# A change to a kernel

A Trainium2 kernel in Tile. Each change is traced through the code before it is run; then its result is given, and at the end why.

## The inputs

From the reference program:

~~~python
D_MODEL = 1024
BATCH = 1
SEQ = 256
DEPTH = 2
D_MIX = D_MODEL
HEAD_DIM = 64
RET_HEADS = 4
RET_WIDTH = RET_HEADS * HEAD_DIM
RET_CHUNK = 128
ROPE_BASE = 10000.0
NSA_HEADS = 8
NSA_KV_HEADS = 2
NSA_GROUP = NSA_HEADS // NSA_KV_HEADS
NSA_WIDTH = NSA_HEADS * HEAD_DIM
NSA_KV_WIDTH = NSA_KV_HEADS * HEAD_DIM
CMP_LEN = 32
CMP_STRIDE = 16
SEL_LEN = 64
N_SELECT = 16
WINDOW = 512
NSA_QBLOCK = 64
N_BRANCH = 3
FORCE_SCORE = 1.0e4
LRU_WIDTH = D_MIX - RET_WIDTH - NSA_WIDTH
LRU_BLOCKS = 4
LRU_BLOCK_DIM = LRU_WIDTH // LRU_BLOCKS
CONV_WIDTH = 4
LRU_C = 8.0
DEEPNORM_ALPHA = (2.0 * DEPTH) ** 0.25
DEEPNORM_BETA = (8.0 * DEPTH) ** -0.25
LN_EPS = 1e-5
IN_SIZES = (RET_WIDTH,) * 4 + (NSA_WIDTH,) + (NSA_KV_WIDTH,) * 6 + (NSA_WIDTH, NSA_HEADS * N_BRANCH, LRU_WIDTH, LRU_WIDTH)
D_IN = sum(IN_SIZES)
IN_SPLIT_POINTS = tuple(int(v) for v in np.cumsum(IN_SIZES)[:-1])
N_MIXERS = 2
DSW_GROUPS = ((128, 1), (512, 4), (2048, 16))
DSW_N_GROUPS = len(DSW_GROUPS)
def setup_inputs(seed=0):
    out = dict(first_inputs(seed))
    for name, value in second_inputs(seed + 1).items():
        if name != "x":
            out[name + "_2"] = value
    return out
def setup_inputs(seed=0):
    import zlib
    import numpy as np
    out = dict(_drawn_inputs(seed))
    spreads = {}
    factors = {'nsa_cmp_pos': 4.6,
     'lru_conv_b': 4.727,
     'lru_b_a': 8.0,
     'lru_b_x': 8.0,
     'norm_mix_2': 6.167,
     'norm_ffn_2': 3.516,
     'a_q_gain_2': 8.0,
     'a_k_gain_2': 8.0,
     'b_q_gain_2': 8.0,
     'b_k_gain_2': 8.0}
    for name, (base, spread) in spreads.items():
        noise = np.random.default_rng([zlib.crc32(name.encode()), seed]).standard_normal(out[name].shape)
        drawn = base * np.exp(spread * noise) if base else spread * noise
        out[name] = __import__('jax').numpy.asarray(drawn.astype(out[name].dtype))
    for name, factor in factors.items():
        out[name] = (out[name] * factor).astype(out[name].dtype)
    return out
~~~

## The kernel

This version passes the check below. Parts that the changes do not touch are left out, as marked.

~~~python
import math
from contextlib import ExitStack
import numpy as np
import concourse.bass as bass
import concourse.tile as tile
from concourse import mybir
F32 = mybir.dt.float32
F32R = mybir.dt.float32r
AF = mybir.ActivationFunctionType
OP = mybir.AluOpType
AX = mybir.AxisListType
S, D, DEPTH, DFF = 256, 1024, 2, 4096
ALPHA = (2.0 * DEPTH) ** 0.25
LN_EPS, RMS_EPS = 1e-5, 1e-6
NEG = -1e30
BIG = 3.0e38
NSA_C0 = 1024
REL_BUCKETS, REL_MAX = 32, 2048
def _pair(c0):
    return np.concatenate([np.r_[c0 + 64 * r:c0 + 64 * r + 64, c0 + 64 * (4 + r):c0 + 64 * (4 + r) + 64]
                           for r in range(4)])
def _chunks():
    r8 = list(range(8))
    halves = (r8[:4], r8[4:])
    ng, nq = _pair(2304), _pair(1024)
# ... lines 26 to 64 left out
CHUNKS = _chunks()
# ... lines 66 to 69 left out
W_TOTAL = _o
T_COS, T_SIN, T_NSIN = 0, 64, 128
T_VT, T_CM, T_DEC, T_MASK, T_BD = 192, 240, 272, 1296, 1552
T_N = 1560
P_POS, P_CW, P_CB, P_BA, P_BX, P_LAM, P_GAIN, P_G = 0, 128, 144, 148, 152, 156, 160, 164
P_N = 196
def _wrow(name, l, r):
    if name == "w_out" and 2 <= r < 6:
        return _pair(256)[(r - 2) * 128:(r - 1) * 128]
    return np.arange(r * 128, r * 128 + 128)
def _pack_weights(inp):
    w = np.empty(W_TOTAL, np.float32)
    for k, (a, l, rows, cols) in CHUNKS.items():
        off, nk, n = OFFS[k]
        m = 64 * nk * n
        for i in range(2):
            r = np.stack([_wrow(a, l, x) for x in rows[i * nk // 2:(i + 1) * nk // 2]], axis=1)
            w[off + i * m:off + i * m + m] = np.asarray(inp[a])[l][r.reshape(-1)][:, cols].reshape(-1)
    return w
# ... lines 89 to 116 left out
def _bucket(dist):
    n = np.maximum(dist, 0)
    nf = np.maximum(n, 1).astype(np.float32)
    half = REL_BUCKETS // 2
    large = half + (np.log(nf / np.float32(half)) / np.float32(math.log(REL_MAX / half))
                    * np.float32(REL_BUCKETS - half)).astype(np.int32)
    return np.where(n < half, n, np.minimum(large, REL_BUCKETS - 1))
def _onehot():
    m = np.arange(256)
    parts = [(2 * (127 - m) + 1, 1, 128), (2 * (127 - m), 1, 128), (2 * (127 - m) - 1, 1, 128),
             (2 * (127 - m), 4, 512), (2 * (127 - m), 16, 2048), (255 - np.arange(384), 1, 2048)]
    cols = []
    for d, dilation, window in parts:
        o = np.zeros((33, len(d)), np.float32)
        ok = (d >= 0) & (d <= window) & (d % dilation == 0)
        o[np.where(ok, _bucket(d), 32), np.arange(len(d))] = 1.0
        cols.append(o)
    return np.concatenate(cols, axis=1)
# ... lines 135 to 178 left out
    def __init__(self, halves, per, n):
        self.halves, self.per, self.n = halves, per, n
    def of(self, k, part):
        i, j = divmod(k, self.per)
        return self.halves[i][part][:, j * self.n:(j + 1) * self.n]
    def h(self, k):
        return self.of(k, 0)
    def l(self, k):
        return self.of(k, 1)
BANKS = {"acc": 2, "o": 1, "s": 3, "t": 2}
OUT_TAGS = ('acc', 'acc', 'o', 't')
EARLY = (0,)
HYB = [
    ("s A1.0 A1.1 turn.1 turn.0 ksw tab A3.0 A3.1 kvc cmp nq0 A2.0 lx A2.1 nq1 br.1 br.0 ret brt.1 brt.0 "
     "conv1 retn conv0 a2.1 rett a3.0 a1.1 ng0 lg a0.1 a3.1 lru ng1 O0.0 y1 a2.0 a1.0 y3 a0.0 y2 O1.0 O2.0 "
     "x O0.1 [ O3.0 S0 O2.1 O1.1 R0.0 O3.1 R0.1 ] S1 R1.0 R1.1"),
    ("A1.0 A3.0 A1.1 kvc nq1 nq0 A3.1 A2.0 turn.0 A2.1 turn.1 cmp ret retn ksw br.0 br.1 brt.0 a3.0 a0.0 "
     "brt.1 a2.0 rett a0.1 [ ng0 ] a1.0 a1.1 lx conv1 conv0 lg lru y2 a2.1 ng1 a3.1 O0.0 O2.0 y3 O3.0 y1 "
     "O1.0 O2.1 x S0 O1.1 O0.1 R0.0 O3.1 S1 R0.1 R1.0 R1.1")]
DSW = ("k0.0 b0 q0.0 b1 b3 q0.1 k0.1 q1.0 v0.0 v0.1 k1.0 k1.1 b2 q1.1 q3.0 q3.1 q2.0 v1.0 v1.1 q2.1 a0.1 "
    "k2.0 a0.0 a1.1 v2.0 k2.1 k3.0 k3.1 a1.0 v2.1 a2.0 v3.0 a2.1 v3.1 a3.0 a3.1 O0.0 [ O1.0 O1.1 R0.1 "
    "R0.0 O0.1 R1.0 R1.1 ]")
MOBA = ("b0 b1 q1.0 q0.0 q1.1 v1 a1.0.0 q0.1 v0 a1.0.1 a1.1.1 b2 q2.0 a0.1.1 a1.1.0 a0.0.0 a0.1.0 q2.1 a0.0.1 "
    "q3.0 v2 a2.0.1 a2.0.0 q3.1 b3 v3 a2.1.0 a3.1.0 a2.1.1 O0.0 a3.0.0 a3.0.1 O2.0 O1.0 O3.0 a3.1.1 R0.0 "
    "O2.1 O1.1 O3.1 O0.1 [ R0.1 R1.0 ] R1.1")
FFN = " ".join(["E r U1 U2"] + [f"D{c}.0 D{c}.1" + (f" U{c + 3}" if c < 13 else "") for c in range(14)]
               + ["D14.0 D15.0 [ D14.1 R0.0 D15.1 R0.1 ] R1.0 R1.1"])
FFN = [FFN, FFN]
TLSIM = True
APART = (False, True)
LN_ACT = (False, False)
W_BUFS = 8
R_BUFS = 3
WARM = 48
E2_BUFS = 5
Y_BUFS = 4
QT_BUFS = 4
V_BUFS = 3
PR_BUFS = 4
PT_BUFS = 3
PR2_BUFS = 5
PT2_BUFS = 5
LONG_BUFS = 4
def body(ctx, tc, a, out, stop=None):
    nc = tc.nc
    V, A, T, G = nc.vector, nc.scalar, nc.tensor, nc.gpsimd
    wts = a["wts"]
    cst = ctx.enter_context(tc.tile_pool(name="cst", bufs=1))
    wp = ctx.enter_context(tc.tile_pool(name="wp", bufs=3))
    ap_ = ctx.enter_context(tc.tile_pool(name="act", bufs=1))
    sp = ctx.enter_context(tc.tile_pool(name="small", bufs=3))
    ctx1 = ctx.enter_context(ExitStack())
    one = ctx1.enter_context(tc.tile_pool(name="block1", bufs=1))
    ps = ctx.enter_context(tc.tile_pool(name="ps", bufs=4, space=bass.MemoryType.PSUM))
    dr = ctx.enter_context(tc.tile_pool(name="dr", bufs=1, space=bass.MemoryType.DRAM))
    def e2(name="e2"):
        return ap_.tile([128, 512], F32, name=name, tag="e2", bufs=E2_BUFS)
    def bank(tag, name):
        return ps.tile([128, 512], F32, name=name, tag=tag, bufs=BANKS[tag])
    def small(n, name):
        return sp.tile([128, n], F32, name=name, tag=name)
    def load_half(key, i, pieces=1):
        off, nk, n = OFFS[key]
        m = nk // 2 * n
        h = wp.tile([128, 1024], F32R, name="wh", tag="wh", bufs=W_BUFS)
        l = wp.tile([128, 1024], F32R, name="wl", tag="wl", bufs=W_BUFS)
        rt = wp.tile([128, 1024], F32, name="wr", tag="wr", bufs=R_BUFS)
        w = m // pieces
        for c in range(0, m, w):
            raw = rt[:, c:c + w]
            nc.sync.dma_start(raw, bass.AP(tensor=wts.tensor, offset=wts.offset + off + i * 128 * m + c,
                                           ap=[[m, 128], [1, w]]))
            split(h[:, c:c + w], l[:, c:c + w], raw)
        return h, l
    def load(key):
        off, nk, n = OFFS[key]
        return Chunk([load_half(key, i) for i in range(2)], nk // 2, n)
    def mm3(o, sh, sl, mh, ml, start, stop):
        T.matmul(o, sh, mh, start=start, stop=False)
        T.matmul(o, sh, ml, start=False, stop=False)
        T.matmul(o, sl, mh, start=False, stop=stop)
    def new_xT():
        return (ap_.tile([128, 8, S], F32R, name="xh", tag="xh"), ap_.tile([128, 8, S], F32R, name="xl", tag="xl"))
    def split(h, l, src):
        A.activation(h, src, AF.Copy)
        V.tensor_tensor(l, src, h.bitcast(F32), op=OP.subtract)
    zero = cst.tile([128, 128], mybir.dt.bfloat16, name="zero")
# ... lines 266 to 277 left out
    ident = cst.tile([128, 128], F32, name="ident")
    tab = one.tile([128, T_N], F32, name="tab")
    par = cst.tile([128, P_N], F32, name="par")
# ... lines 281 to 283 left out
    xn = [cst.tile([128, D], F32, name=f"xn{t}") for t in range(2)]
    rel = cst.tile([33, 24], F32, name="rel")
    mask = tab[:, T_MASK:T_MASK + 256]
    nhalf = cst.tile([128, 16], F32, name="nhalf")
    G.memset(nhalf, -0.5)
    bias_d = dr.tile([8, 1280], F32, name="bias_d")
    bias_m = dr.tile([16, 384], F32, name="bias_m")
    sp4 = cst.tile([128, 4], F32, name="sp4")
    nsp4 = cst.tile([128, 4], F32, name="nsp4")
    hb = cst.tile([128, 8], F32, name="hb")
    gains = cst.tile([128, 2], F32, name="gains")
    def behind(dst, src):
        G.tensor_copy(dst[:1, :1], src[:1, :1])
    def tables(src):
        behind(tab[:, T_DEC:], src)
        nc.sync.dma_start(tab[:, T_DEC:], a["tab"][:, 128 + T_DEC:])
    def setup():
        lam = par[:, P_LAM:P_LAM + 4]
        V.tensor_scalar(hb, par[:, P_BA:P_BA + 8], 0.5, None, op0=OP.mult)
        nlam, e, z, z2, s_ = (small(4, n) for n in ("nlam", "lame", "lamz", "lamz2", "lams"))
        V.tensor_scalar(nlam, lam, -1.0, None, op0=OP.mult)
        V.tensor_tensor(e, lam, nlam, op=OP.min)
        A.activation(e, e, AF.Exp)
        V.tensor_scalar(z, e, 2.0, None, op0=OP.add)
        V.reciprocal(z, z)
        V.tensor_tensor(z, z, e, op=OP.mult)
        V.tensor_tensor(z2, z, z, op=OP.mult)
# ... lines 311 to 314 left out
        V.tensor_tensor(s_, s_, z, op=OP.mult)
        V.tensor_scalar(nlam, nlam, 0.0, 4.0, op0=OP.max, op1=OP.mult)
        V.scalar_tensor_tensor(sp4, s_, 8.0, nlam, op0=OP.mult, op1=OP.add)
# ... lines 318 to 322 left out
    def biases(_):
        nc.sync.dma_start(rel, a["rel"])
        for c, n, h, m, dst in ((0, 512, 0, 8, bias_d[:, :512]), (512, 256, 0, 8, bias_d[:, 512:768]),
# ... lines 326 to 333 left out
            nc.sync.dma_start(dst, b_sb[:m, :n])
    def bias_rows(dst, src, row):
        n, w = dst.shape[1:]
        step = src.shape[1] if w == 256 else 256
        src = src[row:row + 1, :]
        for b in range(4):
            nc.sync.dma_start(dst[32 * b:32 * b + 32],
                              bass.AP(tensor=src.tensor, offset=src.offset + 96 - 32 * b,
                                      ap=[[1, 32], [step, n], [1, w]]))
        V.stream_shuffle(dst, dst, [31 - i for i in range(32)])
    def a_proj(chunks, out_, t, parity=False):
        ks = [(c, k) for c in chunks for k in range(2 * c.per)]
        q = slice(t, S, 2) if parity else slice(t * 128, t * 128 + 128)
        for i, (c, k) in enumerate(ks):
            mm3(out_, xh[:, i, q], xl[:, i, q], c.h(k), c.l(k), i == 0, i == len(ks) - 1)
    def b_proj(c, j, o):
        for k in range(8):
            q = slice(j * 128, j * 128 + 128)
            T.matmul(o, c.h(k)[:, q], xh[:, k], start=k == 0, stop=False)
            T.matmul(o, c.h(k)[:, q], xl[:, k], start=False, stop=False)
            T.matmul(o, c.l(k)[:, q], xh[:, k], start=False, stop=k == 7)
    def b_pair(key, name):
        c = load(key)
        o = bank("acc", name)
        for j in range(2):
            b_proj(c, j, o[:, j * 256:(j + 1) * 256])
        return o
    def rpow(o, v, n):
        G.tensor_tensor(o, v, nhalf[:, :n], op=OP.pow)
    def new_y():
        return (ap_.tile([128, 2, S], F32R, name="yh", tag="yh", bufs=Y_BUFS),
                ap_.tile([128, 2, S], F32R, name="yl", tag="yl", bufs=Y_BUFS))
    def accumulators():
        x = [bank(t, "o") for t in OUT_TAGS]
        return [x[:2], x[2:]]
    def out_steps(keys, ys):
# ... lines 370 to 385 left out
        return os_, {f"O{i}.{t}": (lambda i=i, t=t: part(i, t)) for i in range(n) for t in range(2)}
    def run(steps, order):
        with ExitStack() as s:
            for x in order.split():
                if x == "[":
                    s.enter_context(tc.manual_schedule(engines={T.engine}))
                elif x == "]":
                    s.close()
                else:
                    steps.pop(x)()
        assert not steps, steps
    def softmax_unit(scores, width, adds, gate=None, apart=False):
        ng = len(adds)
        pr = pool.tile([128, 512], F32, name="pr", tag="pr", bufs=PR_BUFS if pool is one else PR2_BUFS)
        nm, dn = small(4, "anm"), small(4, "adn")
        groups = [slice(i * width, i * width + width) for i in range(ng)]
        c, i, s0, s, row = 0, 0, 0, None, None
        for q, *ops, n in scores:
            if s is None or (apart and q.base_partition() != row):
                s, s0, row = bank("s", "as"), c, q.base_partition()
            if len(ops) == 1:
                T.matmul(s[:, c - s0:c - s0 + n], q, ops[0], start=True, stop=True)
            else:
                mm3(s[:, c - s0:c - s0 + n], q, *ops, True, True)
            c += n
            while i < ng and groups[i].stop <= c:
                x, y, m = pr[:, groups[i]], s[:, groups[i].start - s0:groups[i].stop - s0], adds[i]
                if len(m.shape) == 3:
                    x, y = (z.rearrange("p (b c) -> p b c", b=2) for z in (x, y))
                V.tensor_tensor_reduce(x, y, m, -1.0, BIG, OP.add, OP.min, nm[:, i:i + 1])
                i += 1
        for i, g in enumerate(groups):
            A.activation(pr[:, g], pr[:, g], AF.Exp, scale=-1.0, bias=nm[:, i:i + 1], accum_out=dn[:, i:i + 1])
        V.reciprocal(dn[:, :ng], dn[:, :ng])
        if gate is not None:
            V.tensor_tensor(dn[:, :ng], dn[:, :ng], gate, op=OP.mult)
        for i, g in enumerate(groups):
            V.tensor_scalar(pr[:, g], pr[:, g], dn[:, i:i + 1], None, op0=OP.mult)
        pt = pool.tile([128, 512], F32, name="pt", tag="pt", bufs=PT_BUFS if pool is one else PT2_BUFS)
        tp = bank("t", "atp")
        for j in range(0, c, 128):
            T.transpose(tp[:, j:j + 128], pr[:, j:j + 128], ident)
        A.activation(pt[:, :c], tp[:, :c], AF.Copy)
        return pt
    pool = one
    def hybrid(l, nxt, before):
        nonlocal xh, xl
        ys = [new_y() for _ in range(4)]
        qkT = one.tile([128, 4, S], F32, name="qkT", tag="qkT", bufs=1)
        qh, ql = (one.tile([128, 4, S], F32R, name=n, tag=n, bufs=1) for n in ("qh", "ql"))
        kh, kl = (one.tile([128, 2, S], F32R, name=n, tag=n, bufs=1) for n in ("kh", "kl"))
        v = one.tile([128, 2, 256], F32, name="nv", tag="nv", bufs=1)
        rv = one.tile([128, 2, 256], F32, name="rv", tag="rv", bufs=1)
        rg, vcb, *att = (one.tile([128, 2, S], F32, name=n, tag="long", bufs=LONG_BUFS)
                         for n in ("rg", "vcb", "att", "att"))
        vcb = vcb.rearrange("p k s -> p (k s)")
        pcT = one.tile([128, S], F32, name="pcT", tag="pcT", bufs=1)
        kch, kcl = (one.tile([128, 32], F32R, name=n, tag=n, bufs=1) for n in ("kch", "kcl"))
        mem, w, gate = {}, {}, [None] * 2
        if l == 0:
            w["A1"] = first
        def proj(n, t, cols):
            if n not in w:
                w[n] = [load((n, l, i)) for i in (0, 1)]
            o = bank("acc", n + "o")
            a_proj(w[n], o[:, :cols], t)
            return o
# ... lines 453 to 464 left out
        def turned(t):
            t1 = mem.pop(("rot", t))
            tp = bank("t", "rtp")
            for j in range(4):
                T.transpose(tp[:, j * 128:(j + 1) * 128], t1[:, j * 128:(j + 1) * 128], ident)
            A.activation(qkT[:, :, t * 128:t * 128 + 128], tp.rearrange("p (j s) -> p j s", j=4), AF.Copy)
        def ret_values(t):
            o = proj("A2", t, 512)
            A.activation(rv[:, t], o[:, :256], AF.Copy)
            A.activation(rg[:, t], o[:, 256:], AF.Tanh, scale=0.5)
            V.scalar_tensor_tensor(rg[:, t], rg[:, t], 1.0, o[:, 256:], op0=OP.add, op1=OP.mult)
        def nsa_values(t):
            o = proj("A3", t, 280)
            A.activation(v[:, t], o[:, :256], AF.Copy)
            g = gate[t] = small(24, "gate")
            A.activation(g, o[:, 256:280], AF.Tanh, scale=0.5)
            V.scalar_tensor_tensor(g, g, 1.0, tab[:, T_VT + 24 * t:T_VT + 24 * t + 24], op0=OP.add, op1=OP.mult)
        def cmp_rows():
            cw = mem["cw"] = []
            for kv in range(2):
                cw.append(one.tile([128, 1024], F32, name="cw", tag="big", bufs=2))
# ... lines 486 to 489 left out
            for j in range(2):
                t2 = e2("t2")
                pos = par[:, P_POS + 64 * l + 32 * j:P_POS + 64 * l + 32 * j + 32].rearrange("p (b c) -> p b c", b=2)
                for g in range(2):
                    ks = o[g * 64:g * 64 + 64, j * 256:(j + 1) * 256]
                    for b in range(2):
                        src = bass.AP(tensor=ks.tensor, offset=ks.offset + b, ap=[ks.ap[0], [2, 16], [16, 15]])
                        V.tensor_tensor(t2[b * 64:b * 64 + 64, :480].rearrange("p (c g n) -> p c g n", g=2, n=15)[:, :, g],
                                        src, pos[g * 64:g * 64 + 64, b, :, None].to_broadcast([64, 16, 15]), op=OP.add)
                t2s.append(t2)
        def keys():
            o = b_pair(("B", l, "ksw"), "ksw")
            split(*(x.rearrange("p b s -> p (b s)") for x in (kh, kl)), o)
        def queries(i):
            o = b_pair(("B", l, f"nq{i}"), "nq")
            hi, lo = (x[:, 2 * i:2 * i + 2].rearrange("p j s -> p (j s)") for x in (qh, ql))
            A.activation(hi, o, AF.Copy, scale=0.125)
            V.scalar_tensor_tensor(lo, o, 0.125, hi.bitcast(F32), op0=OP.mult, op1=OP.subtract)
        def ret_sums():
# ... lines 509 to 536 left out
        def ret_turned():
            yn = mem.pop("yn")
            ytp = bank("t", "ytp")
            for t in range(2):
                for j in range(2):
                    T.transpose(ytp[:, j * 256 + t * 128:j * 256 + t * 128 + 128],
                                yn[:, t * 256 + j * 128:t * 256 + j * 128 + 128], ident)
            split(ys[0][0], ys[0][1], ytp.rearrange("p (k s) -> p k s", k=2))
        def compress():
# ... lines 546 to 548 left out
                for kv in range(2):
                    T.matmul(cps[kv * 64:kv * 64 + 64, :30], cw[kv][:, i * 64:i * 64 + 64],
                             t2s[kv][:, i * 30:(i + 1) * 30], start=i == 0, stop=i == 15)
            vcT = one.tile([64, 128], F32, name="vcT", tag="vcT", bufs=1)
            kcb = one.tile([128, 32], F32, name="kcb", tag="kcb", bufs=1)
            G.memset(kcb, 0.0)
            G.memset(vcT, 0.0)
            V.tensor_copy(kcb[:64, 0:15], cps[:64, 0:15])
            V.tensor_copy(kcb[64:, 16:31], cps[:64, 15:30])
# ... lines 558 to 564 left out
        def branch(t):
# ... lines 566 to 569 left out
            pc = mem["pc", t] = one.tile([128, 8, 16], F32, name="pc", tag="pc", bufs=2)
# ... lines 571 to 582 left out
        def branch_turned(t):
            pc = mem.pop(("pc", t))
            pcp = bank("t", "pcp")
            T.transpose(pcp[:, :128], pc.rearrange("p h n -> p (h n)"), ident)
            A.activation(pcT[:, t * 128:t * 128 + 128], pcp[:, :128], AF.Copy)
        def attention(r, t):
            n = 128 * (t + 1)
            q = slice(t * 128, t * 128 + 128)
            hs = range(2)
            sg = [tuple(x[64 * g:64 * g + 64, r, q] for x in (qh, ql))
                  + tuple(x[64 * g:64 * g + 64, :, :n] for x in (kh, kl)) + (2 * n,) for g in hs]
            m = mask[:, 256 - n:]
            if t == 0:
                gt = gate[0].rearrange("p (g r b) -> p g r b", g=2, r=4)[:, :, r, 1:]
                pt = softmax_unit(sg, n, [m] * 4, gt, APART[0])
                pts = [pt[:, :256], pt[:, 256:512]]
            else:
                pts = [softmax_unit(sg[g:g + 1], n, [m] * 2, gate[1][:, 3 * (4 * g + r) + 1:3 * (4 * g + r) + 3])
                       for g in hs]
            op = bank("o", "nop")
            T.matmul(op[:, :128], vcb[:, r * 128:(r + 1) * 128], pcT[:, q], start=True, stop=False)
            for b in range(2):
                for j in range(t + 1):
# ... lines 606 to 610 left out
        def lru_rows():
            bdw = mem["bdw"] = one.tile([128, 512], F32, name="bdw", tag="long", bufs=LONG_BUFS)
            nc.sync.dma_start(bdw, a["bd"][:, l * 512:l * 512 + 512])
            o = b_pair(("B", l, "lx"), "lx")
            lxp = mem["lxp"] = one.tile([128, 2, 260], F32, name="lxp", tag="lxp", bufs=1)
            G.memset(lxp[:, :, :4], 0.0)
            A.activation(lxp[:, :, 4:], o.rearrange("p (j s) -> p j s", j=2), AF.Copy)
            mem["xc"], mem["la"], mem["lt"], mem["li"] = (
                one.tile([128, 512], F32, name=n, tag="lru", bufs=4) for n in ("xc", "la", "lt", "li"))
# ... lines 620 to 638 left out
        def lru():
            xc, la, lt, li = (mem[n] for n in ("xc", "la", "lt", "li"))
            a2 = e2("a2")
            A.activation(a2, la, AF.Square)
            V.scalar_tensor_tensor(lt, a2, 1.0, lt, op0=OP.add, op1=OP.mult)
            A.activation(lt, lt, AF.Sqrt, scale=0.25)
            V.scalar_tensor_tensor(li, li, 1.0, xc, op0=OP.add, op1=OP.mult)
            V.tensor_tensor(li, li, lt, op=OP.mult)
            for j in range(2):
                q = slice(j * 256, j * 256 + 256)
                V.tensor_tensor_scan(lt[:, q], la[:, q], li[:, q], 0.0, op0=OP.mult, op1=OP.add)
        def silu2(n):
            o = b_pair(("B", l, n), n)
            th = mem[n] = one.tile([128, 512], F32, name=n + "t", tag="gt", bufs=3)
            A.activation(th, o, AF.Tanh, scale=0.5)
            V.scalar_tensor_tensor(th, th, 1.0, o, op0=OP.add, op1=OP.mult)
        def gated(n, i):
            th, (yh, yl) = mem.pop(n), (x.rearrange("p k s -> p (k s)") for x in ys[i])
            if i == 1:
                V.scalar_tensor_tensor(th, mem["lt"], 0.5, th, op0=OP.mult, op1=OP.mult)
            else:
                V.tensor_tensor(th, th, att[i - 2].rearrange("p k s -> p (k s)"), op=OP.mult)
            split(yh, yl, th)
        def stats(t):
            if not gb:
                for nme in ("lng", "lnb"):
                    gb.append(one.tile([128, 1024], F32, name="lngb", tag="big", bufs=2))
# ... lines 666 to 689 left out
            mem["norm", t] = nm, rs, sub
        def norm(t, hf):
            q = halves[hf]
            nm, rs, sub = mem["norm", t]
            V.scalar_tensor_tensor(xn[t][:, q], xn[t][:, q], nm, gb[0][:, q], op0=sub, op1=OP.mult)
            V.scalar_tensor_tensor(xn[t][:, q], xn[t][:, q], rs, gb[1][:, q], op0=OP.mult, op1=OP.add)
            transposed(xT, t, hf, nxt)
        halves = [slice(hf * 512, hf * 512 + 512) for hf in range(2)]
        gb, xT = [], []
        os_, steps = out_steps([("O", l, i) for i in range(4)], ys)
        for t in range(2):
# ... lines 701 to 706 left out
            for r in range(4):
                steps[f"a{r}.{t}"] = lambda r=r, t=t: attention(r, t)
        steps |= {"kvc": cmp_rows, "ksw": keys, "ret": ret_sums, "retn": ret_norm, "rett": ret_turned,
                  "cmp": compress, "lx": lru_rows, "lru": lru, "lg": lambda: silu2("lg"),
                  "y1": lambda: gated("lg", 1), "x": lambda: before(att[0][:, 0])}
        if l == 0:
            steps |= {"tab": lambda: tables(kh.bitcast(F32)[:, 0]), "s": setup}
        run(steps, HYB[l])
        xh, xl = xT
    def transposed(xT, t, hf, gi):
        tp = bank("s", "xtp")
        for j in range(4):
            c = hf * 512 + j * 128
            T.transpose(tp[:, j * 128:j * 128 + 128], xn[t][:, c:c + 128], ident)
        h, l = (x[:, 4 * hf:4 * hf + 4, t * 128:t * 128 + 128] for x in xT)
        tv = tp.rearrange("p (j s) -> p j s", j=4)
        if gi is None:
            return split(h, l, tv)
        g = [par[:, P_G + 8 * gi + 4 * hf + j:P_G + 8 * gi + 4 * hf + j + 1] for j in range(4)]
        for j in range(4):
            A.activation(h[:, j], tv[:, j], AF.Copy, scale=g[j])
        for j in range(4):
            V.scalar_tensor_tensor(l[:, j], tv[:, j], g[j], h[:, j].bitcast(F32), op0=OP.mult, op1=OP.subtract)
    def rms(name):
        out_ = []
        for t in range(2):
            sq, ss, r = e2("sq"), small(2, name + "s"), small(1, name)
            for hf in range(2):
                A.activation(sq, xn[t][:, hf * 512:hf * 512 + 512], AF.Square, accum_out=ss[:, hf:hf + 1])
            V.tensor_tensor(r, ss[:, 0:1], ss[:, 1:2], op=OP.add)
            V.tensor_scalar(r, r, 1.0 / D, RMS_EPS, op0=OP.mult, op1=OP.add)
            rpow(r, r, 1)
            out_.append(r)
        return out_
    def head_norm(src, n, r, r2, name):
        ms, sq, o = small(n, name + "ms"), e2("qsq"), e2("qn")
        by = "p (h d) -> p h d"
        A.activation(o[:, :n * 64], src, AF.Copy)
        src = o[:, :n * 64]
        A.activation(sq[:, :n * 64], src, AF.Square)
        V.tensor_reduce(ms, sq[:, :n * 64].rearrange(by, d=64), axis=AX.X, op=OP.add)
        V.tensor_scalar(ms, ms, r2, RMS_EPS, op0=OP.mult, op1=OP.add)
        rpow(ms, ms, n)
        V.tensor_scalar(ms, ms, r, None, op0=OP.mult)
        V.tensor_tensor(o[:, :n * 64].rearrange(by, d=64), src.rearrange(by, d=64),
                        ms[:, :, None].to_broadcast([128, n, 64]), op=OP.mult)
        return o
    def squares(r, name):
        out_ = []
        for t in range(2):
            r2 = small(1, name)
            V.tensor_scalar(r2, r[t], r[t], 1.0 / 64, op0=OP.mult, op1=OP.mult)
            out_.append(r2)
        return out_
    def values(pairs, yh, yl):
        op = bank("o", "aop")
        n = len(pairs[0])
        for i in range(n):
            for hd in range(2):
                T.matmul(op[64 * hd:64 * hd + 64, :128], pairs[hd][i][0], pairs[hd][i][1], start=i == 0, stop=i == n - 1)
        split(yh, yl, op[:, :128])
    def residual_steps(os_, scale, gi):
        xT = []
        def add(t, hf):
            if gi is not None and not xT:
                xT.extend(new_xT())
# ... lines 773 to 782 left out
    def dsw(r, gi):
        nonlocal xh, xl
        ro = []
        def deviations():
            if not ro:
                o = bank("t", "ro")
                for t in range(2):
                    for u in range(2):
                        T.matmul(o[64 * t:64 * t + 64, u:u + 1], ident[:, u::2], r[t], start=True, stop=True)
                rp = small(2, "rp")
                A.activation(rp, o[:, :2], AF.Copy)
                ro.extend([rp[:, 0:1], rp[:, 1:2]])
            return ro
        r2 = squares(r, "r2")
        ys = [new_y() for _ in range(2)]
        mem = {}
        def biased(s):
            mem["b", s] = bias = pool.tile([128, 10, 128], F32, name="bias", tag="bias", bufs=2)
            bias_rows(bias, bias_d, 2 * s)
        def proj(n, s, t):
            if t == 0:
                mem["w", n, s] = [load(("d" + n, s, j)) for j in (0, 1)]
                mem[n, s] = (pool.tile([128, 2, 384], F32, name="dv", tag="v", bufs=V_BUFS) if n == "v" else
                             pool.tile([128, 4, S], F32, name=f"d{n}T", tag="qT", bufs=QT_BUFS))
            o = bank("acc", "d" + n)[:, :384]
            a_proj(mem["w", n, s], o, t, n == "v")
            dst = mem[n, s]
            if n == "v":
                return A.activation(dst[:, t], o, AF.Copy, scale=deviations()[t])
            x = head_norm(o, 6, r[t], r2[t], "d")
            tp = bank("t", "dtp")
            for j in range(3):
                T.transpose(tp[:, j * 128:j * 128 + 128], x[:, j * 128:j * 128 + 128], ident)
            A.activation(dst.rearrange("p g (u s) -> p g u s", u=2)[:, :3, :, t * 64:t * 64 + 64],
                         tp[:, :384].rearrange("p (j i u) -> p j u i", j=3, u=2),
                         AF.Copy, scale=gains[:, 0:1] if n == "q" else 1.0)
        def attend(s, t):
            bias, qT, kT, v = (mem[x, s] for x in "bqkv")
            yh, yl = ys[s // 2]
            q = slice(t * 128, t * 128 + 128)
            pairs = []
            for hd in range(2):
                b = slice(64 * hd, 64 * hd + 64)
                x = bias[:, 5 * hd:5 * hd + 5].rearrange("p b c -> p (b c)")
                x = bass.AP(tensor=x.tensor, offset=x.offset + 128 * (1 - t), ap=[x.ap[0], [256 + 128 * t, 2], [1, 256]])
                pt = softmax_unit([(qT[b, 0, q], kT[b, 0], 256), (qT[b, 1, q], kT[b, 1, q], 128),
                                   (qT[b, 2, q], kT[b, 2, q], 128)], 512, [x])
                pairs.append([(v[:, u, 128 * g + 64 * hd:128 * g + 64 * hd + 64], pt[:, 128 * j:128 * j + 128])
                              for j, (u, g) in enumerate(((0, 0), (1, 0), (t, 1), (t, 2)))])
            values(pairs, yh[:, s % 2, t::2], yl[:, s % 2, t::2])
        os_, steps = out_steps([("do", j) for j in range(2)], ys)
        for s in range(4):
            steps[f"b{s}"] = lambda s=s: biased(s)
            for t in range(2):
                steps |= {f"{n}{s}.{t}": lambda n=n, s=s, t=t: proj(n, s, t) for n in "qkv"}
                steps[f"a{s}.{t}"] = lambda s=s, t=t: attend(s, t)
        xT, more = residual_steps(os_, None, gi)
        run(steps | more, DSW)
        if xT:
            xh, xl = xT
    def moba(r, gi):
# ... lines 844 to 846 left out
        mem = {}
        def biased(s):
            mem["b", s] = bias = pool.tile([128, 4, 256], F32, name="mbias", tag="bias", bufs=2)
            bias_rows(bias, bias_m, 4 * s)
        def proj(s, t):
            if t == 0:
                mem["w", s] = [load(("mqk", s, j)) for j in (0, 1)]
                mem["q", s] = pool.tile([128, 4, S], F32, name="mqT", tag="qT", bufs=QT_BUFS)
            o = bank("acc", "mqk")
            a_proj(mem["w", s], o, t)
            qT = mem["q", s]
            x = head_norm(o, 8, r[t], r2[t], "m")
            tp = bank("t", "mtp")
            for j in range(4):
                T.transpose(tp[:, j * 128:j * 128 + 128], x[:, j * 128:j * 128 + 128], ident)
            tv = tp.rearrange("p (j s) -> p j s", j=4)
            q = slice(t * 128, t * 128 + 128)
            A.activation(qT[:, 0:2, q], tv[:, 0:2], AF.Copy, scale=gains[:, 1:2])
            A.activation(qT[:, 2:4, q], tv[:, 2:4], AF.Copy)
        def mv(s):
            v = mem["v", s] = pool.tile([128, 2, 384], F32, name="mv", tag="v", bufs=V_BUFS)
            c = load(("mv", s))
            o = bank("acc", "mv")
            for t in range(2):
                a_proj([c], o[:, t * 256:t * 256 + 256], t)
                A.activation(v[:, t, :256], o[:, t * 256:t * 256 + 256], AF.Copy, scale=r[t])
        def attend(s, p, t):
            bias, qT, v = (mem[x, s] for x in "bqv")
            yh, yl = ys[s]
            n = 128 * (t + 1)
            q = slice(t * 128, t * 128 + 128)
            pt = softmax_unit([(qT[64 * hd:64 * hd + 64, p, q], qT[64 * hd:64 * hd + 64, 2 + p, :n], n)
                               for hd in range(2)], n, [bias[:, 2 * p + hd, 256 - n:] for hd in range(2)],
                              None, APART[1])
            pairs = [[(v[:, j, 128 * p + 64 * hd:128 * p + 64 * hd + 64],
                       pt[:, hd * n + j * 128:hd * n + j * 128 + 128]) for j in range(t + 1)]
                     for hd in range(2)]
            values(pairs, yh[:, p, q], yl[:, p, q])
        os_, steps = out_steps([("mo", j) for j in range(4)], ys)
# ... lines 886 to 895 left out
    def ffn(i, gi):
        nonlocal xh, xl
        os_ = accumulators()
        hid, w2 = {}, {}
        def up(c):
            w = load(("f1", i, c))
            yh, yl = hid[c] = new_y()
            o = bank("s", "f1")
            for j in range(2):
                b_proj(w, j, o[:, j * 256:j * 256 + 256])
            z = e2("fz")
            A.activation(z, o, AF.Relu)
            V.tensor_tensor(z, z, z, op=OP.mult)
            split(yh.rearrange("p k s -> p (k s)"), yl.rearrange("p k s -> p (k s)"), z)
        def up_early(cs):
            ws = [load(("f1", i, c)) for c in cs]
            for c in cs:
                hid[c] = new_y()
            for t in range(2):
                q = slice(t * 128, t * 128 + 128)
                for c, w in zip(cs, ws):
                    o = bank("s", "f1")
                    a_proj([w], o[:, :256], t)
                    z = e2("fz")
                    A.activation(z[:, :256], o[:, :256], AF.Relu)
                    V.tensor_tensor(z[:, :256], z[:, :256], z[:, :256], op=OP.mult)
                    tp = bank("t", "ftp")
                    for j in range(2):
                        T.transpose(tp[:, j * 128:j * 128 + 128], z[:, j * 128:j * 128 + 128], ident)
                    split(hid[c][0][:, :, q], hid[c][1][:, :, q], tp[:, :256].rearrange("p (j s) -> p j s", j=2))
        def down(c, t):
            yh, yl = hid[c]
            w = w2[c]
            q = slice(t * 128, t * 128 + 128)
            for hf in range(2):
                for k in range(2):
                    x = slice(hf * 512, hf * 512 + 512)
                    mm3(os_[t][hf], yh[:, k, q], yl[:, k, q], w.h(k)[:, x], w.l(k)[:, x],
                        c == 0 and k == 0, c == 15 and k == 1)
        def down_step(c, t):
            if c not in w2:
                w2[c] = load(("f2", i, c))
            down(c, t)
        def norms():
            for x in rms("r"):
                q = small(1, "fr2")
                V.tensor_tensor(q, x, x, op=OP.mult)
                r2.append(q)
        r2 = []
        xT, steps = residual_steps(os_, r2, gi)
        steps |= {"E": lambda: up_early(EARLY), "r": norms}
        steps |= {f"U{c}": lambda c=c: up(c) for c in range(16) if c not in EARLY}
        steps |= {f"D{c}.{t}": lambda c=c, t=t: down_step(c, t) for c in range(16) for t in range(2)}
        run(steps, FFN[i])
        if xT:
            xh, xl = xT
    def dump():
        for t in range(2):
            nc.sync.dma_start(out[t * 128:t * 128 + 128, :], xn[t])
    def load_x(src):
        for t in range(2):
            behind(xn[t], src)
            nc.sync.dma_start(xn[t], a["xn"][t])
# ... lines 959 to 962 left out
    if stop == 2:
        return dump()
    ctx1.close()
    pool = ctx.enter_context(tc.tile_pool(name="block2", bufs=1, reuse_waits="tile"))
    dsw(rms("r"), 1 if stop != 3 else None)
    if stop == 3:
        return
    ffn(0, 2 if stop != 4 else None)
    if stop == 4:
        return
    moba(rms("r"), 3 if stop != 5 else None)
    if stop == 5:
        return
    ffn(1, None)
def build(arrays, stop=None):
    import concourse.bacc as bacc
    nc = bacc.Bacc("TRN2", target_bir_lowering=False, num_devices=1)
    aps = {n: nc.dram_tensor("in_" + n, x.shape, mybir.dt.from_np(x.dtype), kind="ExternalInput").ap()
           for n, x in arrays.items()}
    out = nc.dram_tensor("out_0", (S, D), F32, kind="ExternalOutput").ap()
    with tile.TileContext(nc, schedule_with_timeline_sim=TLSIM) as tc:
        with ExitStack() as ctx:
            body(ctx, tc, aps, out, stop)
    return nc
def kernel(**inputs):
    from concourse.bass_utils import run_bass_kernel_spmd
    arrays = _pack(inputs)
    nc = build(arrays)
    r = run_bass_kernel_spmd(nc, [{"in_" + n: x for n, x in arrays.items()}], core_ids=[0])
    return r.results[0]["out_0"].reshape(1, S, D)
~~~

## The check

Each version is built for the chip and then run in the instruction-level simulator with its race detector on. The run must end, and the outputs must be finite and agree with the reference within bounds. A version can fail by a data race, a semaphore race, a deadlock, NaN or inf, wrong values, a read of memory that it has not written, or a refusal by the build. The simulator fills memory that was never written with NaN and refuses most reads of bytes that still belong to an earlier tile. Tile gives a tile its slot at its first write; tiles of one tag take their slots in the order in which the code first writes them, while other ready work may be reordered; a deadlock over slots is found when the kernel is built.

## Change 1, to the kernel above

~~~diff
--- before.py
+++ after.py
@@ -195,26 +195,24 @@
     ("A1.0 A3.0 A1.1 kvc nq1 nq0 A3.1 A2.0 turn.0 A2.1 turn.1 cmp ret retn ksw br.0 br.1 brt.0 a3.0 a0.0 "
      "brt.1 a2.0 rett a0.1 [ ng0 ] a1.0 a1.1 lx conv1 conv0 lg lru y2 a2.1 ng1 a3.1 O0.0 O2.0 y3 O3.0 y1 "
      "O1.0 O2.1 x S0 O1.1 O0.1 R0.0 O3.1 S1 R0.1 R1.0 R1.1")]
-DSW = ("k0.0 b0 q0.0 b1 b3 q0.1 k0.1 q1.0 v0.0 v0.1 k1.0 k1.1 b2 q1.1 q3.0 q3.1 q2.0 v1.0 v1.1 q2.1 a0.1 "
-    "k2.0 a0.0 a1.1 v2.0 k2.1 k3.0 k3.1 a1.0 v2.1 a2.0 v3.0 a2.1 v3.1 a3.0 a3.1 O0.0 [ O1.0 O1.1 R0.1 "
-    "R0.0 O0.1 R1.0 R1.1 ]")
-MOBA = ("b0 b1 q1.0 q0.0 q1.1 v1 a1.0.0 q0.1 v0 a1.0.1 a1.1.1 b2 q2.0 a0.1.1 a1.1.0 a0.0.0 a0.1.0 q2.1 a0.0.1 "
-    "q3.0 v2 a2.0.1 a2.0.0 q3.1 b3 v3 a2.1.0 a3.1.0 a2.1.1 O0.0 a3.0.0 a3.0.1 O2.0 O1.0 O3.0 a3.1.1 R0.0 "
-    "O2.1 O1.1 O3.1 O0.1 [ R0.1 R1.0 ] R1.1")
+DSW = ("b0 k0.0 q0.0 k0.1 q0.1 b1 k1.0 v0.0 k1.1 v0.1 q1.0 q1.1 a0.0 v1.0 a0.1 v1.1 k2.0 b2 k2.1 a1.0 q2.0 a1.1 "
+    "q2.1 v2.0 v2.1 k3.0 b3 k3.1 a2.0 q3.0 a2.1 q3.1 O0.0 v3.0 v3.1 O0.1 a3.0 a3.1 [ O1.0 O1.1 R0.1 "
+    "R0.0 R1.0 R1.1 ]")
+MOBA = ("b0 q0.0 b1 q0.1 v0 q1.0 a0.0.0 q1.1 a0.0.1 a0.1.1 v1 a0.1.0 b2 q2.0 a1.0.0 a1.1.1 q2.1 a1.0.1 v2 a1.1.0 "
+    "q3.0 O0.0 b3 a2.0.0 a2.0.1 q3.1 a2.1.1 v3 a2.1.0 O1.0 O0.1 a3.0.1 a3.1.1 a3.0.0 O1.1 a3.1.0 O2.0 O2.1 [ O3.0 R0.0 "
+    "O3.1 R0.1 R1.0 R1.1 ]")
 FFN = " ".join(["E r U1 U2"] + [f"D{c}.0 D{c}.1" + (f" U{c + 3}" if c < 13 else "") for c in range(14)]
                + ["D14.0 D15.0 [ D14.1 R0.0 D15.1 R0.1 ] R1.0 R1.1"])
 FFN = [FFN, FFN]
 TLSIM = True
-APART = (False, True)
 LN_ACT = (False, False)
 W_BUFS = 8
 R_BUFS = 3
 WARM = 48
 E2_BUFS = 5
 Y_BUFS = 4
-QT_BUFS = 4
 V_BUFS = 3
-PR_BUFS = 4
+PR_BUFS = 3
 PT_BUFS = 3
 PR2_BUFS = 5
 PT2_BUFS = 5
@@ -229,12 +227,19 @@
     sp = ctx.enter_context(tc.tile_pool(name="small", bufs=3))
     ctx1 = ctx.enter_context(ExitStack())
     one = ctx1.enter_context(tc.tile_pool(name="block1", bufs=1))
-    ps = ctx.enter_context(tc.tile_pool(name="ps", bufs=4, space=bass.MemoryType.PSUM))
+    ctxp = ctx.enter_context(ExitStack())
+    ps = ctxp.enter_context(tc.tile_pool(name="ps", bufs=4, space=bass.MemoryType.PSUM))
     dr = ctx.enter_context(tc.tile_pool(name="dr", bufs=1, space=bass.MemoryType.DRAM))
     def e2(name="e2"):
         return ap_.tile([128, 512], F32, name=name, tag="e2", bufs=E2_BUFS)
+    banks = BANKS
     def bank(tag, name):
-        return ps.tile([128, 512], F32, name=name, tag=tag, bufs=BANKS[tag])
+        return ps.tile([128, 512], F32, name=name, tag=tag, bufs=banks[tag])
+    def new_banks(use):
+        nonlocal ps, banks
+        ctxp.close()
+        ps = ctxp.enter_context(tc.tile_pool(name="ps", bufs=4, space=bass.MemoryType.PSUM, reuse_waits="tile"))
+        banks = use
     def small(n, name):
         return sp.tile([128, n], F32, name=name, tag=name)
     def load_half(key, i, pieces=1):
@@ -394,26 +399,17 @@
                 else:
                     steps.pop(x)()
         assert not steps, steps
-    def softmax_unit(scores, width, adds, gate=None, apart=False):
-        ng = len(adds)
+    def softmax_unit(scores, width, gate=None):
+        ng = len(scores)
         pr = pool.tile([128, 512], F32, name="pr", tag="pr", bufs=PR_BUFS if pool is one else PR2_BUFS)
         nm, dn = small(4, "anm"), small(4, "adn")
         groups = [slice(i * width, i * width + width) for i in range(ng)]
-        c, i, s0, s, row = 0, 0, 0, None, None
-        for q, *ops, n in scores:
-            if s is None or (apart and q.base_partition() != row):
-                s, s0, row = bank("s", "as"), c, q.base_partition()
-            if len(ops) == 1:
-                T.matmul(s[:, c - s0:c - s0 + n], q, ops[0], start=True, stop=True)
-            else:
-                mm3(s[:, c - s0:c - s0 + n], q, *ops, True, True)
-            c += n
-            while i < ng and groups[i].stop <= c:
-                x, y, m = pr[:, groups[i]], s[:, groups[i].start - s0:groups[i].stop - s0], adds[i]
-                if len(m.shape) == 3:
-                    x, y = (z.rearrange("p (b c) -> p b c", b=2) for z in (x, y))
-                V.tensor_tensor_reduce(x, y, m, -1.0, BIG, OP.add, OP.min, nm[:, i:i + 1])
-                i += 1
+        c = ng * width
+        for i, (y, m) in enumerate(scores):
+            x = pr[:, groups[i]]
+            if len(m.shape) == 3:
+                x = x.rearrange("p (b c) -> p b c", b=2)
+            V.tensor_tensor_reduce(x, y, m, -1.0, BIG, OP.add, OP.min, nm[:, i:i + 1])
         for i, g in enumerate(groups):
             A.activation(pr[:, g], pr[:, g], AF.Exp, scale=-1.0, bias=nm[:, i:i + 1], accum_out=dn[:, i:i + 1])
         V.reciprocal(dn[:, :ng], dn[:, :ng])
@@ -427,13 +423,27 @@
             T.transpose(tp[:, j:j + 128], pr[:, j:j + 128], ident)
         A.activation(pt[:, :c], tp[:, :c], AF.Copy)
         return pt
+    def halves_split(h, l, src, axis):
+        for hd in range(2):
+            b = slice(64 * hd, 64 * hd + 64)
+            x = (b,) + (slice(None),) * axis + (hd,)
+            A.activation(h[x], src[b], AF.Copy)
+        for hd in range(2):
+            b = slice(64 * hd, 64 * hd + 64)
+            x = (b,) + (slice(None),) * axis + (hd,)
+            V.tensor_tensor(l[x], src[b], h[x].bitcast(F32), op=OP.subtract)
+    def zeroed(x, axis):
+        for hd in range(2):
+            G.memset(x[(slice(64 - 64 * hd, 128 - 64 * hd),) + (slice(None),) * axis + (hd,)].bitcast(F32), 0.0)
     pool = one
+    kz = [one.tile([128, 2, 2, S], F32R, name=n, tag=n, bufs=1) for n in ("kh", "kl")]
+    for x in kz:
+        zeroed(x, 0)
     def hybrid(l, nxt, before):
         nonlocal xh, xl
         ys = [new_y() for _ in range(4)]
         qkT = one.tile([128, 4, S], F32, name="qkT", tag="qkT", bufs=1)
         qh, ql = (one.tile([128, 4, S], F32R, name=n, tag=n, bufs=1) for n in ("qh", "ql"))
-        kh, kl = (one.tile([128, 2, S], F32R, name=n, tag=n, bufs=1) for n in ("kh", "kl"))
         v = one.tile([128, 2, 256], F32, name="nv", tag="nv", bufs=1)
         rv = one.tile([128, 2, 256], F32, name="rv", tag="rv", bufs=1)
         rg, vcb, *att = (one.tile([128, 2, S], F32, name=n, tag="long", bufs=LONG_BUFS)
@@ -499,7 +509,7 @@
                 t2s.append(t2)
         def keys():
             o = b_pair(("B", l, "ksw"), "ksw")
-            split(*(x.rearrange("p b s -> p (b s)") for x in (kh, kl)), o)
+            halves_split(*kz, o.rearrange("p (b s) -> p b s", b=2), 0)
         def queries(i):
             o = b_pair(("B", l, f"nq{i}"), "nq")
             hi, lo = (x[:, 2 * i:2 * i + 2].rearrange("p j s -> p (j s)") for x in (qh, ql))
@@ -549,7 +559,7 @@
                 for kv in range(2):
                     T.matmul(cps[kv * 64:kv * 64 + 64, :30], cw[kv][:, i * 64:i * 64 + 64],
                              t2s[kv][:, i * 30:(i + 1) * 30], start=i == 0, stop=i == 15)
-            vcT = one.tile([64, 128], F32, name="vcT", tag="vcT", bufs=1)
+            vcT = e2("vcT")[:64, :128]
             kcb = one.tile([128, 32], F32, name="kcb", tag="kcb", bufs=1)
             G.memset(kcb, 0.0)
             G.memset(vcT, 0.0)
@@ -589,16 +599,22 @@
             n = 128 * (t + 1)
             q = slice(t * 128, t * 128 + 128)
             hs = range(2)
-            sg = [tuple(x[64 * g:64 * g + 64, r, q] for x in (qh, ql))
-                  + tuple(x[64 * g:64 * g + 64, :, :n] for x in (kh, kl)) + (2 * n,) for g in hs]
             m = mask[:, 256 - n:]
             if t == 0:
                 gt = gate[0].rearrange("p (g r b) -> p g r b", g=2, r=4)[:, :, r, 1:]
-                pt = softmax_unit(sg, n, [m] * 4, gt, APART[0])
+                s = bank("s", "as")
+                mm3(s.rearrange("p (g b n) -> p g b n", g=2, b=2), qh[:, r, q], ql[:, r, q],
+                    *(x[:, :, :, :128] for x in kz), True, True)
+                pt = softmax_unit([(s[:, n * i:n * i + n], m) for i in range(4)], n, gt)
                 pts = [pt[:, :256], pt[:, 256:512]]
             else:
-                pts = [softmax_unit(sg[g:g + 1], n, [m] * 2, gate[1][:, 3 * (4 * g + r) + 1:3 * (4 * g + r) + 3])
-                       for g in hs]
+                pts = []
+                for g in hs:
+                    s = bank("s", "as")
+                    mm3(s.rearrange("p (b n) -> p b n", b=2), qh[:, r, q], ql[:, r, q], *(x[:, g] for x in kz),
+                        True, True)
+                    pts.append(softmax_unit([(s[:, n * i:n * i + n], m) for i in range(2)], n,
+                                            gate[1][:, 3 * (4 * g + r) + 1:3 * (4 * g + r) + 3]))
             op = bank("o", "nop")
             T.matmul(op[:, :128], vcb[:, r * 128:(r + 1) * 128], pcT[:, q], start=True, stop=False)
             for b in range(2):
@@ -710,11 +726,12 @@
                   "cmp": compress, "lx": lru_rows, "lru": lru, "lg": lambda: silu2("lg"),
                   "y1": lambda: gated("lg", 1), "x": lambda: before(att[0][:, 0])}
         if l == 0:
-            steps |= {"tab": lambda: tables(kh.bitcast(F32)[:, 0]), "s": setup}
+            steps |= {"tab": lambda: tables(kz[0].bitcast(F32)[:64, 0, 0]), "s": setup}
         run(steps, HYB[l])
         xh, xl = xT
     def transposed(xT, t, hf, gi):
-        tp = bank("s", "xtp")
+        tp = (bank("s", "xtp") if banks["s"] > 1 or hf == 0 else
+              ps.tile([128, 2, 512], F32, name="xtp", tag="as", bufs=1)[:, 0])
         for j in range(4):
             c = hf * 512 + j * 128
             T.transpose(tp[:, j * 128:j * 128 + 128], xn[t][:, c:c + 128], ident)
@@ -738,6 +755,16 @@
             rpow(r, r, 1)
             out_.append(r)
         return out_
+    def new_q():
+        return [pool.tile([128, 3, S], F32R, name=n, tag=n, bufs=2) for n in ("aqh", "aql")]
+    def new_keys(shape):
+        x = [pool.tile(shape, F32R, name=n, tag=n, bufs=2) for n in ("akh", "akl")]
+        for y in x:
+            zeroed(y, len(shape) - 3)
+        return x
+    def scaled_split(h, l, src, g):
+        A.activation(h, src, AF.Copy, scale=g)
+        V.scalar_tensor_tensor(l, src, g, h.bitcast(F32), op0=OP.mult, op1=OP.subtract)
     def head_norm(src, n, r, r2, name):
         ms, sq, o = small(n, name + "ms"), e2("qsq"), e2("qn")
         by = "p (h d) -> p h d"
@@ -803,7 +830,7 @@
             if t == 0:
                 mem["w", n, s] = [load(("d" + n, s, j)) for j in (0, 1)]
                 mem[n, s] = (pool.tile([128, 2, 384], F32, name="dv", tag="v", bufs=V_BUFS) if n == "v" else
-                             pool.tile([128, 4, S], F32, name=f"d{n}T", tag="qT", bufs=QT_BUFS))
+                             new_q() if n == "q" else new_keys([128, 3, 2, 2, 128]))
             o = bank("acc", "d" + n)[:, :384]
             a_proj(mem["w", n, s], o, t, n == "v")
             dst = mem[n, s]
@@ -813,20 +840,27 @@
             tp = bank("t", "dtp")
             for j in range(3):
                 T.transpose(tp[:, j * 128:j * 128 + 128], x[:, j * 128:j * 128 + 128], ident)
-            A.activation(dst.rearrange("p g (u s) -> p g u s", u=2)[:, :3, :, t * 64:t * 64 + 64],
-                         tp[:, :384].rearrange("p (j i u) -> p j u i", j=3, u=2),
-                         AF.Copy, scale=gains[:, 0:1] if n == "q" else 1.0)
+            c = slice(t * 64, t * 64 + 64)
+            if n == "q":
+                for u in range(2):
+                    scaled_split(*(x.rearrange("p g (u s) -> p g u s", u=2)[:, :3, u, c] for x in dst),
+                                 tp[:, :384].rearrange("p (j i u) -> p j u i", j=3, u=2)[:, :, u], gains[:, 0:1])
+            else:
+                halves_split(*(x[:, :, :, :, c] for x in dst), tp[:, :384].rearrange("p (j i u) -> p j u i", j=3, u=2), 2)
         def attend(s, t):
-            bias, qT, kT, v = (mem[x, s] for x in "bqkv")
+            bias, (qh, ql), (kh, kl), v = (mem[x, s] for x in "bqkv")
             yh, yl = ys[s // 2]
             q = slice(t * 128, t * 128 + 128)
             pairs = []
+            sc = ps.tile([128, 2, 2, 2, 128], F32, name="as", tag="as", bufs=1)
+            mm3(sc[:, 0], qh[:, 0, q], ql[:, 0, q], *(x[:, 0].rearrange("p u h c -> p h u c") for x in (kh, kl)),
+                True, True)
+            for g in (1, 2):
+                mm3(sc[:, 1, :, g - 1], qh[:, g, q], ql[:, g, q], kh[:, g, t], kl[:, g, t], True, True)
             for hd in range(2):
-                b = slice(64 * hd, 64 * hd + 64)
                 x = bias[:, 5 * hd:5 * hd + 5].rearrange("p b c -> p (b c)")
                 x = bass.AP(tensor=x.tensor, offset=x.offset + 128 * (1 - t), ap=[x.ap[0], [256 + 128 * t, 2], [1, 256]])
-                pt = softmax_unit([(qT[b, 0, q], kT[b, 0], 256), (qT[b, 1, q], kT[b, 1, q], 128),
-                                   (qT[b, 2, q], kT[b, 2, q], 128)], 512, [x])
+                pt = softmax_unit([(sc[:, :, hd].rearrange("p b u c -> p b (u c)"), x)], 512)
                 pairs.append([(v[:, u, 128 * g + 64 * hd:128 * g + 64 * hd + 64], pt[:, 128 * j:128 * j + 128])
                               for j, (u, g) in enumerate(((0, 0), (1, 0), (t, 1), (t, 2)))])
             values(pairs, yh[:, s % 2, t::2], yl[:, s % 2, t::2])
@@ -851,18 +885,18 @@
         def proj(s, t):
             if t == 0:
                 mem["w", s] = [load(("mqk", s, j)) for j in (0, 1)]
-                mem["q", s] = pool.tile([128, 4, S], F32, name="mqT", tag="qT", bufs=QT_BUFS)
+                mem["q", s] = new_q()
+                mem["k", s] = new_keys([128, 2, 2, S])
             o = bank("acc", "mqk")
             a_proj(mem["w", s], o, t)
-            qT = mem["q", s]
             x = head_norm(o, 8, r[t], r2[t], "m")
             tp = bank("t", "mtp")
             for j in range(4):
                 T.transpose(tp[:, j * 128:j * 128 + 128], x[:, j * 128:j * 128 + 128], ident)
             tv = tp.rearrange("p (j s) -> p j s", j=4)
             q = slice(t * 128, t * 128 + 128)
-            A.activation(qT[:, 0:2, q], tv[:, 0:2], AF.Copy, scale=gains[:, 1:2])
-            A.activation(qT[:, 2:4, q], tv[:, 2:4], AF.Copy)
+            scaled_split(*(x[:, :2, q] for x in mem["q", s]), tv[:, 0:2], gains[:, 1:2])
+            halves_split(*(x[:, :, :, q] for x in mem["k", s]), tv[:, 2:4], 1)
         def mv(s):
             v = mem["v", s] = pool.tile([128, 2, 384], F32, name="mv", tag="v", bufs=V_BUFS)
             c = load(("mv", s))
@@ -871,13 +905,14 @@
                 a_proj([c], o[:, t * 256:t * 256 + 256], t)
                 A.activation(v[:, t, :256], o[:, t * 256:t * 256 + 256], AF.Copy, scale=r[t])
         def attend(s, p, t):
-            bias, qT, v = (mem[x, s] for x in "bqv")
+            bias, (qh, ql), k, v = (mem[x, s] for x in "bqkv")
             yh, yl = ys[s]
             n = 128 * (t + 1)
             q = slice(t * 128, t * 128 + 128)
-            pt = softmax_unit([(qT[64 * hd:64 * hd + 64, p, q], qT[64 * hd:64 * hd + 64, 2 + p, :n], n)
-                               for hd in range(2)], n, [bias[:, 2 * p + hd, 256 - n:] for hd in range(2)],
-                              None, APART[1])
+            sc = bank("s", "as")
+            mm3(sc[:, :2 * n].rearrange("p (h n) -> p h n", h=2), qh[:, p, q], ql[:, p, q],
+                *(x[:, p, :, :n] for x in k), True, True)
+            pt = softmax_unit([(sc[:, n * hd:n * hd + n], bias[:, 2 * p + hd, 256 - n:]) for hd in range(2)], n)
             pairs = [[(v[:, j, 128 * p + 64 * hd:128 * p + 64 * hd + 64],
                        pt[:, hd * n + j * 128:hd * n + j * 128 + 128]) for j in range(t + 1)]
                      for hd in range(2)]
@@ -964,9 +999,11 @@
         return dump()
     ctx1.close()
     pool = ctx.enter_context(tc.tile_pool(name="block2", bufs=1, reuse_waits="tile"))
+    new_banks(BANKS | {"s": 1})
     dsw(rms("r"), 1 if stop != 3 else None)
     if stop == 3:
         return
+    new_banks(BANKS)
     ffn(0, 2 if stop != 4 else None)
     if stop == 4:
         return
~~~

### Trace

1. The hunks, in order.
 - DSW and MOBA step strings are rewritten. `APART` and `QT_BUFS` go, and `PR_BUFS` becomes 3.
 - `ps` moves into `ctxp`, and `new_banks` closes and reopens it with another bank table.
 - `softmax_unit` now takes ready PSUM scores. `halves_split`, `zeroed` and `kz` [128,2,2,256] are new.
 - `keys`, `attention` and `tables` use `kz`. `vcT` becomes an `e2` slice.
 - `transposed` uses tag "as" (two banks) for hf 1 when `s` has one bank.
 - `new_q`, `new_keys` and `scaled_split` are new. dsw and moba use split queries and zero-padded keys.
 - `new_banks(BANKS | {"s": 1})` comes before dsw, and `new_banks(BANKS)` before the first ffn.

2. PSUM count. The base table is acc 2 + o 1 + s 3 + t 2 = 8 banks. In dsw it is acc 2 + o 1 + s 1 + t 2 = 6, plus `sc` of 2·2·2·128·4 = 4096 bytes, two banks with bufs=1, which makes 8. The Trainium skill gives 8 banks of 2 KiB. The ffn and moba calls run with the old table and never take "as", because `banks["s"] > 1`. The count fits.

3. Are the padded keys fully written? `zeroed` with hd=0 clears partitions 64:128 of head 0, and with hd=1 partitions 0:64 of head 1. `halves_split` writes the complement: hd=0 gives 0:64 and hd=1 gives 64:128.
 - `kz`, axis 0: `h[b, hd]` is [64,2,256], equal to `src[b]`.
 - dsw, axis 2: `new_keys([128,3,2,2,128])` has length 5, so axis is 2, and each half is [64,3,2,64] on both sides. c=0:64 at t=0 and 64:128 at t=1 fill the 128.
 - moba: length 4, axis 1, [64,2,128] against `tv[:, 2:4]`.
 Layer 1 rewrites the data halves of `kz` only, and the zeros stay. Every byte has a writer. Memset on GpSimd goes to SBUF, which is legal, and the subtract has one PSUM input and one SBUF input with the same start partition.

4. Score order. In `attention` t=0, output (g b n) with n=128 gives four groups in the old order. In t=1, `x[:, g]` is [128,2,256] into 512 columns. In dsw, `sc[:, 0]` holds h,u,c and fills one bank. `sc[:, 1, :, g - 1]` holds g=1 at u=0 and g=2 at u=1, each [128,2,128]. The second start clears bits in that bank, but g=1 has finished its three matmuls, and the Trainium skill (PSUM) says `first_mm` clears bits and not data. `sc[:, :, hd]` becomes [128,2,256], matching bias `x`. The moba product has 2n columns, at most 512. The values agree.

5. `vcT` in `e2`: two t2 tiles from `cmp_rows` plus `vcT` make three, and E2_BUFS is 5. The matmuls that free the t2 tiles precede its first memset in the code. Part of `compress` is left out, but this shows no cycle.

6. SBUF in block 1: `kh`/`kl` grow by 4 KiB, `pr` loses 2 KiB and `vcT` loses 0.5 KiB, so growth is 1.5 KiB. Several tiles of the `small` pool lie in omitted lines, so the exact total cannot be formed. Block 2 gains 36 − 16 = 20 KiB, to about 75 KiB from the printed tags, in the room that block 1 leaves. Its printed tags come to much the same size. No overflow is shown.

7. Tag order in the new DSW. `akh` with 2 slots: k0, k1, then k2.0 after a0.1 and k3.0 after a1.1. `bias`: b2 after a0.1, b3 after a1.1. `aqh`: q2.0 after a0.1, q3.0 after a1.1. `v` has three slots, and v3.0 comes after a0.1. Weights: k0 and q0 hold 8 halves together, and later pairs hold no more. These rotate safely.

8. What about the output banks in the same string? `OUT_TAGS = ('acc', 'acc', 'o', 't')` is untouched, and `accumulators` returns `[x[:2], x[2:]]`. So os_[0] is both acc banks, and os_[1] is the only o bank and one t bank. They take slots at their first writes. The body of `part` is left out, but the printed `out_steps` line returns `os_`, and `residual_steps(os_, None, gi)` consumes it in the R steps.

9. Run the end of DSW: `q3.1 O0.0 v3.0 v3.1 O0.1 a3.0 a3.1 [ O1.0 O1.1 R0.1 ...`. Taking the row index as ffn does, `os_[t][hf]`, O0.0 takes acc slots 0 and 1. Then v3.0 calls `bank("acc", "d" + n)`, a third acc tile. An acc slot is free only after R0.0 or R0.1 reads it. Those need O1.0, which reads `ys[1]`, whose last quarter comes from a3.0 and a3.1. Those read `mem["v", 3]`, written by v3. The cycle is v3 bank → R0 → O1.0 → a3 → v3.

10. Does another index of the accumulators avoid it? O0.1 is also before a3.0. After O0.0 and O0.1 all four accumulators are occupied, whatever their order. `values`, called by a3.0, takes `bank("o", "aop")`, and o has one buffer. That slot waits for the R steps, which need O1, which needs a3. A second cycle remains.

11. Can reordering cure it? Tiles of one tag are first written in code order, so v3's acc tile stays behind O0.0's, and a3's o tile behind O0.1's. The old DSW put `O0.0` after `v3.1` and `a3.1`, and the old MOBA put `O0.0` after `v3` and all O*.1 after `a3.1.1`, so neither cycle existed there. The reopened pool keeps acc at 2 and o at 1.

12. MOBA repeats it: `O0.0 b3 a2.0.0 a2.0.1 q3.1` puts an acc projection behind the acc accumulators, and `O0.1 a3.0.1` puts `bank("o")` behind the o accumulator. DSW comes first in the program.

13. Weighing. Padding, shapes, score order and bank count close. The slot cycle in DSW holds on every schedule, since it comes from code order of the tags. The remaining doubt is the omitted body of `part`, which could copy partial sums out early, and the SBUF total, which cannot be formed. The forecast is a slot deadlock found at build.

Verdict before the run: it deadlocks (chance of passing: 12 in 100).

### Result

The version deadlocked.

~~~text
DeadlockException: Deadlock detected!
Tile dv_5025 (needed by I-5026, InstMatmult from kernel.py::262) is waiting for a slot of tag 'acc' of pool 'ps' (bufs=2); all of that tag's slots are held by o_4986, o_4987.
Tile wh_5394 (needed by I-5398, InstActivation from kernel.py::268) is waiting for a slot of tag 'wh' (without tag= or offset=, a tile's tag is its name) of pool 'wp' (bufs=8); all of that tag's slots are held by wh_5000, wh_5006, wh_5012, wh_5018, wh_5191, wh_5197, wh_5294, wh_5300.
Tile wr_5470 (needed by I-5471, InstDMACopy from kernel.py::254) is waiting for a slot of tag 'wr' (without tag= or offset=, a tile's tag is its name) of pool 'wp' (bufs=3); all of that tag's slots are held by wr_5396, wr_5402, wr_5464.
Tile akh_7603 (needed by I-7605, InstMemset from kernel.py::437) is waiting for a slot of tag 'akh' (without tag= or offset=, a tile's tag is its name) of pool 'block2' (bufs=2); all of that tag's slots are held by akh_7111, akh_7305.
Tile akl_7604 (needed by I-7607, InstMemset from kernel.py::437) is waiting for a slot of tag 'akl' (without tag= or offset=, a tile's tag is its name) of pool 'block2' (bufs=2); all of that tag's slots are held by akl_7112, akl_7306.
Tile mbias_7571 (needed by I-7572, InstDMACopy from kernel.py::345) is waiting for a slot of tag 'bias' of pool 'block2' (bufs=2); all of that tag's slots are held by mbias_7079, mbias_7163.
If the tiles on a line above must be live at the same time, raise bufs= for their tag or give some of them another tag.
  line 1027, in kernel: nc = build(arrays)
  line 1020, in build: with tile.TileContext(nc, schedule_with_timeline_sim=TLSIM) as tc:
~~~

## Trying a fix

Steps 9 and 12 found it: `dv_5025`, the `acc` tile of a `v3` step, waits in `ps` (`bufs=2`) for `o_4986` and `o_4987`, which `O0.0` wrote. Both strings need t=0 outputs after their last projections and t=1 outputs after their last attention.

~~~diff
--- before.py
+++ after.py
@@ -197,8 +197,8 @@
      "O1.0 O2.1 x S0 O1.1 O0.1 R0.0 O3.1 S1 R0.1 R1.0 R1.1")]
 DSW = ("b0 k0.0 q0.0 k0.1 q0.1 b1 k1.0 v0.0 k1.1 v0.1 q1.0 q1.1 a0.0 v1.0 a0.1 v1.1 k2.0 b2 k2.1 a1.0 q2.0 a1.1 "
-    "q2.1 v2.0 v2.1 k3.0 b3 k3.1 a2.0 q3.0 a2.1 q3.1 O0.0 v3.0 v3.1 O0.1 a3.0 a3.1 [ O1.0 O1.1 R0.1 "
+    "q2.1 v2.0 v2.1 k3.0 b3 k3.1 a2.0 q3.0 a2.1 q3.1 v3.0 v3.1 O0.0 a3.0 a3.1 O0.1 [ O1.0 O1.1 R0.1 "
     "R0.0 R1.0 R1.1 ]")
 MOBA = ("b0 q0.0 b1 q0.1 v0 q1.0 a0.0.0 q1.1 a0.0.1 a0.1.1 v1 a0.1.0 b2 q2.0 a1.0.0 a1.1.1 q2.1 a1.0.1 v2 a1.1.0 "
-    "q3.0 O0.0 b3 a2.0.0 a2.0.1 q3.1 a2.1.1 v3 a2.1.0 O1.0 O0.1 a3.0.1 a3.1.1 a3.0.0 O1.1 a3.1.0 O2.0 O2.1 [ O3.0 R0.0 "
+    "q3.0 b3 a2.0.0 a2.0.1 q3.1 a2.1.1 v3 a2.1.0 O0.0 O1.0 a3.0.1 a3.1.1 a3.0.0 a3.1.0 O2.0 O0.1 O1.1 O2.1 [ O3.0 R0.0 "
     "O3.1 R0.1 R1.0 R1.1 ]")
 FFN = " ".join(["E r U1 U2"] + [f"D{c}.0 D{c}.1" + (f" U{c + 3}" if c < 13 else "") for c in range(14)]
~~~

After `O0.0` no step of either string asks for `acc`, and after `O0.1` none asks for `o`; one `t` bank stays free. Weight halves held between t=0 and t=1 outputs likely stay within eight, as in the old MOBA order. The other waits in the message should go with the first. Hidden faults in the new PSUM pools, zero-padded keys or numerics remain possible, but the slot cycle itself is closed. Chance of passing: 80 in 100.

The patched version passed the check.

The run confirms that ending the `acc` projections before the t=0 outputs, and the attention units before the t=1 outputs, removes the deadlock; the patched version was not run on a chip. Both strings were changed in one run, so neither string's edit is proven alone. For MOBA the orders that the try calls needed are enough, but not shown to be needed. The claims about weight halves and about the banks that no later step asks for rested partly on left-out lines. The patch cures the fault by moving `O0.0` and the early t=1 outputs later in both strings.

## Why change 1 failed

The deciding rule is the check's: tiles of one tag are first written in code order, and a slot returns only after its tile's last use. An accumulator is last used in the `R` steps, so no projection or attention unit on which those steps depend may ask for a bank that an accumulator holds. Before the change, `O0.0` in DSW stood after `v3.1` and `a3.1`, and in MOBA it stood after `v3`, with the t=1 outputs after `a3.1.1`.

On a chip. The build stops while the instructions are being ordered, so no program exists and nothing reaches a chip.

The trace in hindsight. The forecast was right, and step 9 decided it. One detail there is false: "whose last quarter comes from a3.0 and a3.1". `ys[s // 2]` and `s % 2` make it half of `ys[1]`. Step 9 also rested on an index guessed from `ffn`; the message bears it out. Step 12 points to `q3.1`, but no t=0 attention unit of MOBA reads what `q3.1` writes; over `acc` it is `v3`, also behind `O0.0`, that closes the MOBA cycle. The result settles that the left-out `part` does not free the accumulators early. The SBUF total, open in step 6, is not what stopped the build: the patched version, whose buffers are the same, fits. The second cycle of step 10 and the MOBA repeats of step 12 are not in the message; the patched version has none of them, and each alone was not run.

To carry over. When steps that share tags are reordered, list for each tag the first writes in code order. The build deadlocks when none of the tiles that hold a tag's slots can reach its last use without a later tile of that tag.
